# Larger lent weight ring, a reordered FFN pass schedule with more paired passes, and last-tile work overlapped with the paired FFN passes

A Trainium2 kernel in Tile, reviewed for correctness before it was run.

## The reference

~~~python
import jax, jax.numpy as jnp
from jax import lax
import numpy as np
D_MODEL = 1024
BATCH = 1
SEQ = 1024
DEPTH = 2
DEC_BATCH = 1
DEC_SEQ = 32
PAST_LEN = 256
CHUNK = 64
N_MIXERS = 2
N_SGU_LAYERS = (DEPTH + 1) // 2
N_POOL_LAYERS = DEPTH // 2
D_SGU = 2 * D_MODEL
SGU_GROUPS = 8
SGU_GROUP_DIM = D_SGU // SGU_GROUPS
SGU_LEN = 128
POOL_WINDOWS = (2, 4, 8, 16)
POOL_GROUPS = len(POOL_WINDOWS)
POOL_GROUP_DIM = D_MODEL // POOL_GROUPS
POOL_MAX_W = max(POOL_WINDOWS)
POOL_STATE = POOL_MAX_W - 1
D_FF = 4 * D_MODEL
N_MOD = 6
EPS = 1e-6
kernel_name = "hybrid_sgu_pool_stream_encoder_step"
def rmsnorm(x, g):
    xf = x.astype(jnp.float32)
    y = xf * lax.rsqrt(jnp.mean(xf * xf, axis=-1, keepdims=True) + EPS)
    return (y * g.astype(jnp.float32)).astype(x.dtype)
def sgu_chunk_mask():
    pos = jnp.arange(SGU_LEN)
    return (pos[None, :] // CHUNK) <= (pos[:, None] // CHUNK)
def sgu_mixer(h, w_in, g_v, w_s, b_s, w_out, T):
    bsz, L, _ = h.shape
    z = jax.nn.gelu(h @ w_in)
    u, v = jnp.split(z, 2, axis=-1)
    v = rmsnorm(v, g_v)
    vr = v.reshape(bsz, L // T, T, SGU_GROUPS, SGU_GROUP_DIM)
    w = w_s[:, :T, :T] * sgu_chunk_mask()[:T, :T].astype(w_s.dtype)
    s = jnp.einsum('gij,bnjgd->bnigd', w, vr)
    s = s + jnp.transpose(b_s[:, :T])[None, None, :, :, None]
    s = s.reshape(bsz, L, D_SGU)
    return (u * s) @ w_out, v
def pool_mixer(h_ext, n_out, w_grp, scale):
    bsz, L, _ = h_ext.shape
    hf = h_ext.astype(jnp.float32)
    csum = jnp.pad(jnp.cumsum(hf, axis=1), ((0, 0), (POOL_MAX_W, 0), (0, 0)))
    rows = jnp.arange(L - n_out, L)
    start = POOL_MAX_W + L - n_out
    outs = []
    for g, w in enumerate(POOL_WINDOWS):
        sl = slice(g * POOL_GROUP_DIM, (g + 1) * POOL_GROUP_DIM)
        win = csum[:, start:start + n_out, sl] - csum[:, start - w:start - w + n_out, sl]
        cnt = jnp.minimum(w, rows + 1).astype(jnp.float32)[None, :, None]
        outs.append(win / cnt)
    pooled = jnp.concatenate(outs, axis=-1) - hf[:, L - n_out:]
    pooled = pooled.astype(h_ext.dtype).reshape(bsz, n_out, POOL_GROUPS, POOL_GROUP_DIM)
    y = jnp.einsum('btgc,gcd->btgd', pooled, w_grp).reshape(bsz, n_out, D_MODEL)
    return y * scale
def trunk(x, c, pool_cache, g_norm, w_ada, b_ada, sgu_w_in, sgu_g_v, sgu_w_s, sgu_b_s,
          sgu_w_out, pool_w_grp, pool_scale, ffn_w_up, ffn_w_down):
    sample = pool_cache is not None
    L = x.shape[1]
    sgu_states, pool_states = [], []
    for i in range(DEPTH):
        mod = jax.nn.silu(c) @ w_ada[i] + b_ada[i]
        sh1, sc1, gt1, sh2, sc2, gt2 = jnp.split(mod[:, None, :], N_MOD, axis=-1)
        h = rmsnorm(x, g_norm[i, 0]) * (1 + sc1) + sh1
        j = i // N_MIXERS
        if i % N_MIXERS == 0:
            T = L if sample else SGU_LEN
            mix, v = sgu_mixer(h, sgu_w_in[j], sgu_g_v[j], sgu_w_s[j], sgu_b_s[j], sgu_w_out[j], T)
            if sample:
                sgu_states.append(v)
        else:
            h_ext = jnp.concatenate([pool_cache[j].astype(h.dtype), h], axis=1) if sample else h
            mix = pool_mixer(h_ext, L, pool_w_grp[j], pool_scale[j])
            pool_states.append(h_ext[:, h_ext.shape[1] - POOL_STATE:])
        x = x + gt1 * rmsnorm(mix, g_norm[i, 1])
        h = rmsnorm(x, g_norm[i, 2]) * (1 + sc2) + sh2
        f = jnp.square(jax.nn.relu(h @ ffn_w_up[i])) @ ffn_w_down[i]
        x = x + gt2 * rmsnorm(f, g_norm[i, 3])
    return x, sgu_states, pool_states
def setup_inputs(seed: int = 0) -> dict:
    key = jax.random.key(seed)
    ks = jax.random.split(key, 20)
    f32 = jnp.float32
    nrm = lambda k, shape, s=1.0: (jax.random.normal(k, shape, f32) * s)
    return {
        "x_prompt": nrm(ks[0], (BATCH, SEQ, D_MODEL)),
        "x_sample": nrm(ks[1], (DEC_BATCH, DEC_SEQ, D_MODEL)),
        "cache_pool": nrm(ks[2], (N_POOL_LAYERS, DEC_BATCH, POOL_STATE, D_MODEL)),
        "c_prompt": nrm(ks[3], (BATCH, D_MODEL)),
        "c_sample": nrm(ks[4], (DEC_BATCH, D_MODEL)),
        "g_norm": 1.0 + nrm(ks[5], (DEPTH, 4, D_MODEL), 0.05),
        "w_ada": nrm(ks[6], (DEPTH, D_MODEL, N_MOD * D_MODEL), 0.5 * D_MODEL ** -0.5),
        "b_ada": nrm(ks[7], (DEPTH, N_MOD * D_MODEL), 0.02),
        "sgu_w_in": nrm(ks[8], (N_SGU_LAYERS, D_MODEL, 2 * D_SGU), D_MODEL ** -0.5),
        "sgu_g_v": 1.0 + nrm(ks[9], (N_SGU_LAYERS, D_SGU), 0.05),
        "sgu_w_s": nrm(ks[10], (N_SGU_LAYERS, SGU_GROUPS, SGU_LEN, SGU_LEN), SGU_LEN ** -0.5),
        "sgu_b_s": 1.0 + nrm(ks[11], (N_SGU_LAYERS, SGU_GROUPS, SGU_LEN), 0.1),
        "sgu_w_out": nrm(ks[12], (N_SGU_LAYERS, D_SGU, D_MODEL), D_SGU ** -0.5),
        "pool_w_grp": nrm(ks[13], (N_POOL_LAYERS, POOL_GROUPS, POOL_GROUP_DIM, POOL_GROUP_DIM), POOL_GROUP_DIM ** -0.5),
        "pool_scale": 1.0 + nrm(ks[14], (N_POOL_LAYERS, D_MODEL), 0.1),
        "ffn_w_up": nrm(ks[15], (DEPTH, D_MODEL, D_FF), D_MODEL ** -0.5),
        "ffn_w_down": nrm(ks[16], (DEPTH, D_FF, D_MODEL), D_FF ** -0.5),
    }
def reference(x_prompt, x_sample, cache_pool, c_prompt, c_sample, g_norm, w_ada, b_ada,
              sgu_w_in, sgu_g_v, sgu_w_s, sgu_b_s, sgu_w_out, pool_w_grp, pool_scale,
              ffn_w_up, ffn_w_down):
    y_prompt, _, pool_p = trunk(x_prompt, c_prompt, None, g_norm, w_ada, b_ada, sgu_w_in,
                                sgu_g_v, sgu_w_s, sgu_b_s, sgu_w_out, pool_w_grp, pool_scale,
                                ffn_w_up, ffn_w_down)
    y_sample, sgu_s, pool_s = trunk(x_sample, c_sample, cache_pool, g_norm, w_ada, b_ada, sgu_w_in,
                                    sgu_g_v, sgu_w_s, sgu_b_s, sgu_w_out, pool_w_grp, pool_scale,
                                    ffn_w_up, ffn_w_down)
    state_pool_prompt = jnp.stack(pool_p, axis=0)
    state_sgu_sample = jnp.stack(sgu_s, axis=0)
    state_pool_sample = jnp.stack(pool_s, axis=0)
    return (y_prompt, y_sample, state_pool_prompt, state_sgu_sample, state_pool_sample)
_drawn_inputs = setup_inputs
def setup_inputs(seed=0):
    import zlib
    import numpy as np
    out = dict(_drawn_inputs(seed))
    spreads = {}
    factors = {}
    for name, (base, spread) in spreads.items():
        noise = np.random.default_rng([zlib.crc32(name.encode()), seed]).standard_normal(out[name].shape)
        drawn = base * np.exp(spread * noise) if base else spread * noise
        out[name] = __import__('jax').numpy.asarray(drawn.astype(out[name].dtype))
    for name, factor in factors.items():
        out[name] = (out[name] * factor).astype(out[name].dtype)
    return out
~~~

## The kernel before

This version passed the check below.

Parts that the change does not touch are left out, as marked.

~~~python
from collections import deque
from contextlib import ExitStack
import concourse.bass as bass
import concourse.tile as tile
from concourse import mybir
from concourse.masks import make_identity
from concourse._compat import with_exitstack
F32 = mybir.dt.float32
F32R = mybir.dt.float32r
AF = mybir.ActivationFunctionType
ALU = mybir.AluOpType
AX = mybir.AxisListType
P = 128
D = 1024
KB = D // P
SEQ = 1024
DEC = 32
SGU = 2048
FF = 4096
EPS = 1e-6
HALO = 16
NV = 2
TILES = [(0, 384, 0), (384, 384, 0), (768, 256, DEC)]
NT = len(TILES)
W_SLOTS = 16
LENT = 4
RAW_SLOTS = 3
WINDOWS = (2, 4, 8, 16)
@with_exitstack
def tile_stream_encoder_step(
    ctx: ExitStack,
    tc: tile.TileContext,
    x_prompt,
    x_sample,
    cache_pool,
# ... lines 36 to 54 left out
):
# ... lines 56 to 74 left out
    def pool(name, **kw):
        return ctx.enter_context(tc.tile_pool(name=name, bufs=1, reuse_waits="tile", **kw))
# ... lines 77 to 86 left out
    acc = [const.tile([P, KB, HALO + n], F32, name=f"acc{t}") for t, n in enumerate(ncol)]
    xd = [dram.tile([P, KB, n], F32, name=f"xd{t}") for t, n in enumerate(ncol)]
    vd = dram.tile([SEQ + DEC, SGU], F32, name="vd")
    LAST = [(0, 0, P), (P, 0, P), (ncol[-1] - P, P - DEC, DEC)]
    xtd = dram.tile([32, 4, KB, ncol[-1]], F32, name="xtd")
    ident = const.tile([P, P], F32, name="ident")
    make_identity(nc, ident)
    onesr = const.tile([P, P], F32R, name="ones")
    ones = onesr.bitcast(F32)
    quad = const.tile([P, 32], F32, name="quad")
# ... lines 97 to 99 left out
    part = const.tile([P, 4, NV, 8], F32, name="part")
    inv = const.tile([P, 32], F32, name="inv")
    epsT = const.tile([P, 1], F32, name="eps")
# ... lines 103 to 108 left out
    def room(part, t, name, dtype=F32):
        return work.tile([P, KB, ncol[t]], dtype, tag=f"h{part}{t}", bufs=1, name=name)
    def ps_up(name):
        return psum.tile([P, 512], F32, tag="pu", bufs=2, name=name)
    def ps_dn(name):
        return psum.tile([P, 512], F32, tag="pd", bufs=3, name=name)
    def ps_ms(name):
        return psum.tile([P, 512], F32, tag="pm", bufs=3, name=name)
    def t_m(name):
        return work.tile([P, 384], F32, tag="m", bufs=3, name=name)
    def t_c(name):
        return work.tile([P, 384], F32, tag="c", bufs=3, name=name)
    def t_hid(kind, name, dtype=F32R):
        return work.tile([P, 384], dtype, tag="h" + kind, bufs=5, name=name)
    def t_st(name):
        return work.tile([P, 4], F32, tag="st", bufs=6, name=name)
    junk1 = t_st("junk")[:, 0:1]
    def t_x(name, shape):
        return work.tile(shape, F32, tag="x3", bufs=3, name=name)
    def t_raw(name):
        return work.tile([P, 1024], F32, tag="raw", bufs=RAW_SLOTS, name=name)
# ... lines 130 to 143 left out
    vecs = [
        const.tile([P, sum(k for _, k in parts)], F32, name=f"vec{i}")
# ... lines 146 to 152 left out
    csil = const.tile([P, KB, NV], F32, name="csil")
    csil32 = work.tile([P, NV, 256], F32, tag="aa", bufs=2, name="csil32").rearrange(
# ... lines 155 to 178 left out
    mod = const.tile([P, 2, 48, NV], F32, name="mod")
# ... lines 180 to 184 left out
    coef = const.tile([P, 2, 4, NV, 8], F32, name="coef")
    stream = []
    witem = {}
    def add_w(key, ap, shape, kind="w"):
        stream.append((kind, key, ap, shape))
    def add_ada(l, j):
        sl, q = j // 2, j % 2
        ada_last[(l, sl)] = len(stream)
        stream.append(
            (
                "ada",
                (l, sl, q),
                w_ada[l][q * 512 : (q + 1) * 512, sl * 256 : (sl + 1) * 256].rearrange(
                    "(k p) f -> p k f", p=P
                ),
                (4, 256),
            )
        )
    ada_last = {}
    slots = deque(range(LENT - W_SLOTS, LENT))
    slots.rotate(LENT)
    lent = {"left": LENT, "called": False}
    held = {}
    ring = []
    def w_tile(name, key=None):
        i = slots.popleft()
        if key is None:
            slots.append(i)
        else:
            held.setdefault(key, []).append(i)
        if i < 0:
            dtype = F32 if key is None else F32R
            return work.tile([P, 1024], dtype, tag="W", bufs=W_SLOTS - LENT, name=name)
        dtype = F32 if key is None else F32R
        if ring[:1] != [dtype]:
            ring[:] = dtype, work.tile([P, LENT * 1024], dtype, tag="R", bufs=1, name=f"ring{len(ring)}")
        return ring[1][:, i * 1024 : (i + 1) * 1024]
    def w_free(key):
        for i in held.pop(key):
            if i >= 0 and lent["called"]:
                lent["left"] -= 1
# ... lines 226 to 281 left out
    def w_chunk(n):
        l, c, tiles, m = passes[n]
        for j in range(4 * m):
            f = 4 * c + j
            add_w(
                ("up", n, j),
                ffn_w_up[l][:, f * P : (f + 1) * P].rearrange("(k p) f -> p k f", p=P),
                (8, P),
                ("one", "two")[j % 2] if tiles == PAIR else "w",
            )
        w = 256 // m
        for q in range(4 * m):
            add_w(
                ("dn", n, q),
                ffn_w_down[l][c * 512 : (c + m) * 512, q * w : (q + 1) * w].rearrange(
                    "(j p) d -> p j d", p=P
                ),
                (4 * m, w),
            )
    every = list(range(NT))
    PAIR = every[:2]
    passes = [(0, c, [0], 2) for c in (0, 2)]
    passes += [(0, c, [1], 1) for c in (0, 1)]
    passes += [(0, c, PAIR, 1) for c in range(4, 8)]
    passes += [(0, 2, [1], 2)]
    passes += [(0, c, [NT - 1], 2) for c in (0, 2, 4, 6)]
    passes += [(1, c, [0], 2) for c in (0, 2)]
    passes += [(1, c, [1], 1) for c in range(4)]
    passes += [(1, c, PAIR, 1) for c in range(4, 8)]
    passes += [(1, c, [NT - 1], 2) for c in (0, 2, 4, 6)]
    LEND_AT = ("up", 0, 0)
    rest = []
    def some_ada(n):
        for _ in range(min(n, len(rest))):
            add, l, j = rest.pop(0)
            add(l, j)
    for b in range(3):
        add_x(b)
    for q in range(4):
# ... lines 321 to 323 left out
        if q == 0:
            for b in range(3, 6):
                add_x(b)
    first_ada = len(stream)
    for q in range(4):
        add_w(*v_item(1, q))
        if q < 3:
            add_x(6 + q)
    rest += [(add_ada, 0, j) for j in range(16, 40)] + [(add_wide, 0, j) for j in range(40, 48)]
    some_ada(8)
    for p in range(2, 4):
        w_vpiece(p)
        some_ada(8)
    rest += [(add_wide, 1, j) for j in (*range(8, 16), *range(8), *range(16, 48))]
    mixes = [((0, 1), every), ((2, 3), every), ((4, 5), every[:1]), ((6, 7), every[:1])]
    mixes += [((4, 5), every[1:]), ((6, 7), every[1:])]
    for n in range(len(mixes)):
        w_groups(n)
        if n < 2:
            some_ada(8)
    for n, (l, c, tiles, m) in enumerate(passes):
        w_chunk(n)
        if tiles == PAIR:
            some_ada((6, 2)[l])
        elif l == 0 and tiles == [0]:
            some_ada(4)
    some_ada(99)
    worder = [s[1] for s in stream if s[0] in ("w", "one", "two")]
    wpos = {k: i for i, k in enumerate(worder)}
    for _, key, _, _ in [s for s in stream if s[0] == "two"]:
        for x in ("A1", "A22", "S31", "S24"):
            wpos[("up", key[1], key[2] // 2, x)] = wpos[key]
    raws = {}
    loads = {}
    state = {"issued": 0, "next": 0, "raw": 0, "used": 0, "folds": 0}
    deferred = []
    def in_raw(k):
        kind, key = stream[k][:2]
        return kind != "x" and not (kind == "ada" and k < first_ada)
    x_rows = [
        room("h", t, f"x_rows{t}")
        .rearrange("p k n -> p (k n)")
        .rearrange("p (b k n) -> p b k n", k=KB, n=P if t < NT - 1 else 32)
        for t in range(NT)
    ]
    junk = room("l", NT - 1, "xsq")
    def issue():
        while state["issued"] < len(stream):
# ... lines 372 to 394 left out
            raws[k] = r
            loads[key] = i.ins
            state["issued"] += 1
    def w_pair(key, w=1024):
        names = ["_".join(map(str, (x, *key))) for x in ("wh", "wl")]
        if w == 512:
            x = w_tile(names[0], key)
# ... lines 402 to 404 left out
        return witem[key]
    def w_split(key, r, w=1024):
        wh, wl = w_pair(key, w)
        act(out=wh, in_=r, func=AF.Copy)
        tt(out=wl, in0=r, in1=wh.bitcast(F32), op=ALU.subtract)
    def quads(n, j, r1, r2):
        a11, a12, a21, a22 = r1[:, :512], r1[:, 512:], r2[:, :512], r2[:, 512:]
        key = lambda x: ("up", n, j // 2, x)
        def first():
            w_split(key("A1"), r1)
            w_split(key("A22"), a22, 512)
        def second():
            tt(out=a22, in0=a21, in1=a22, op=ALU.add)
            tt(out=a21, in0=a11, in1=a21, op=ALU.subtract)
            w_split(key("S31"), r2)
        def third():
            tt(out=a11, in0=a22, in1=a11, op=ALU.subtract)
            tt(out=a12, in0=a12, in1=a11, op=ALU.subtract)
            state["raw"] -= 1
            w_split(key("S24"), r1)
            state["raw"] -= 1
        subs.extend([(3, first), (2, second), (2, third)])
    subs = deque()
    def do_w(key, r):
        wh, wl = w_pair(key)
        if key == LEND_AT:
            w_call()
        if key == ("v", 0, 0):
            act(out=wh[:, :512], in_=r[:, :512], func=AF.Copy)
            late_hi.append(lambda: act(out=wh[:, 512:], in_=r[:, 512:], func=AF.Copy))
        else:
            act(out=wh, in_=r, func=AF.Copy)
        if key[:2] == ("v", 0):
            late_lo.append(lambda: tt(out=wl, in0=r, in1=wh.bitcast(F32), op=ALU.subtract))
        else:
            last_lo[key] = tt(out=wl, in0=r, in1=wh.bitcast(F32), op=ALU.subtract)
    late_lo = deque()
    late_hi = []
# ... lines 443 to 494 left out
    def do_ada(l, sl, q, r, w):
        nq = w // 128
        if q == 0:
            aas = [
                work.tile([P, 512], F32, tag="aa", bufs=2, name=f"aa{l}_{sl}_{w}_{i}")
# ... lines 500 to 558 left out
    def x_turn(b, r):
        t = b // 3
        c0 = (b - 3 * t) * P
        for half in range(2):
# ... lines 563 to 567 left out
            src = pt.rearrange("p (a b) -> p a b", a=4)
            if half == 0 or t == 0:
                nc.vector.tensor_copy(dst, src)
            else:
                act(out=dst, in_=src, func=AF.Copy)
    x_turns = deque()
    def do_x(b, r):
# ... lines 575 to 578 left out
            x_turn(b, r)
        else:
            x_turns.append(lambda: x_turn(b, r))
    def stream_ready():
        k = state["next"]
        if k >= len(stream):
            return False
        if subs:
            return len(slots) >= subs[0][0]
        return len(slots) >= {"w": 2, "one": 3, "two": 3}.get(stream[k][0], 0)
    def stream_step():
        if not subs and stream[state["next"]][0] == "one":
            issue()
            state["next"] += 1
        k = state["next"]
        kind, key, ap, shape = stream[k]
        issue()
        run_deferred()
        if kind == "two":
            if not subs:
                quads(key[1], key[2], raws.pop(k - 1), raws.pop(k))
            subs.popleft()[1]()
            if not subs:
                state["next"] += 1
            issue()
            return
        r = raws.pop(k)
        if kind == "w":
            do_w(key, r)
# ... lines 608 to 664 left out
    def weave(streams=1):
        if streams:
            n = 0
            run_deferred()
            while n < streams and stream_ready() and not stream_waits():
                stream_step()
                n += 1
        while time["dve"] < time["pe"] and fillers:
            if not pull():
                break
    def finish(tag):
        while any(f[0] == tag for f in fillers):
            pull(True)
    def spread(t, ss, tag, out, dg):
        npr, nsm = TILES[t][1], TILES[t][2]
        blk = [(c * P, P) for c in range(npr // P)] + ([(npr, nsm)] if nsm else [])
        nb = len(blk)
        ms, r0, q = t_st(f"ms_{tag}"), t_st(f"r0_{tag}"), t_st(f"q_{tag}")
        ts(ms[:, :nb], ss[:, :nb], 1.0 / D, EPS, op0=ALU.mult, op1=ALU.add)
        act(out=r0[:, :nb], in_=ms[:, :nb], func=AF.Sqrt)
        nc.vector.reciprocal(out=r0[:, :nb], in_=r0[:, :nb])
        tt(out=q[:, :nb], in0=r0[:, :nb], in1=r0[:, :nb], op=ALU.mult)
        stt(out=q[:, :nb], in0=q[:, :nb], scalar=-0.5, in1=ms[:, :nb], op0=ALU.mult, op1=ALU.mult)
        stt(out=r0[:, :nb], in0=q[:, :nb], scalar=1.5, in1=r0[:, :nb], op0=ALU.add, op1=ALU.mult)
        yield False
        for b, (c0, w) in enumerate(blk):
            act(out=dg[:w, c0 : c0 + w], in_=ident[:w, :w], func=AF.Copy, scale=r0[:w, b : b + 1])
        yield False
        pb = ps_ms(f"pb_{tag}")
        for b, (c0, w) in enumerate(blk):
            mm(pb[:, c0 : c0 + w], ones[:w, :], dg[:w, c0 : c0 + w], start=True, stop=True)
        out.append(pb)
        yield False
    class Stat:
        def __init__(self, t, tag, split=True):
            self.t, self.tag, self.n, self.split = t, tag, ncol[t], split
        def square(self, k, src=None):
            if k == 0:
                self.sq = room("l", self.t, f"sq_{self.tag}")
            sq = self.sq
            w = 1 if src is None else 2
            act(
                out=sq[:, k, :] if w == 1 else sq[:, k : k + 2, :],
                in_=A(self.t, k) if w == 1 else src,
                func=AF.Square,
            )
            if w == 1:
                for j in [k - 1] if k < 7 else [6, 7] if self.split else [6]:
                    if j == 1 and not self.split:
                        stt(
                            out=sq[:, 0, :],
                            in0=sq[:, 0, :],
                            scalar=epsT,
                            in1=sq[:, j, :],
                            op0=ALU.add,
                            op1=ALU.add,
                        )
                    elif j > 0:
                        tt(out=sq[:, 0, :], in0=sq[:, 0, :], in1=sq[:, j, :], op=ALU.add)
            else:
                for j in [k - 2] if k < 6 else [4, 6]:
                    if j > 0:
                        tt(out=sq[:, 0:2, :], in0=sq[:, 0:2, :], in1=sq[:, j : j + 2, :], op=ALU.add)
                if k == 6:
                    tt(out=sq[:, 0, :], in0=sq[:, 0, :], in1=sq[:, 1, :], op=ALU.add)
            if k + w == KB and self.split:
                self.parts = [
                    work.tile([P, 384], F32R, tag=g, bufs=3, name=f"s{g}_{self.tag}") for g in "cm"
                ]
                a, b = (x[:, : self.n] for x in self.parts)
                act(out=a, in_=sq[:, 0, :], func=AF.Identity, bias=epsT)
                stt(
                    out=b,
                    in0=sq[:, 0, :],
                    scalar=epsT,
                    in1=a.bitcast(F32),
                    op0=ALU.add,
                    op1=ALU.subtract,
                )
        def finish(self, out):
            n = self.n
            yield 1.2
            pn = ps_ms(f"pn_{self.tag}")
            for i, x in enumerate(self.parts):
                mm(pn[:, :n], onesr, x[:, :n], start=i == 0, stop=i == 1)
            tick(0.4)
            q = t_m(f"q_{self.tag}")[:, :n]
            r = work.tile([P, 384], F32, tag="rr", bufs=2, name=f"r_{self.tag}")[:, :n]
            act(out=r, in_=pn[:, :n], func=AF.Abs_reciprocal_sqrt, scale=1.0 / D)
            act(out=q, in_=r, func=AF.Square)
            yield 2.5
            stt(out=q, in0=pn[:, :n], scalar=-0.5 / D, in1=q, op0=ALU.mult, op1=ALU.mult)
            stt(out=r, in0=q, scalar=1.5, in1=r, op0=ALU.add, op1=ALU.mult)
            out.append(r)
            yield False
    def residual(st, l, cf, tag, out, store=True, stat=True, loads=None, r=None):
        t = st.t
        n = ncol[t]
        xos = {}
        def load(k2):
            xos[k2] = t_x(f"xo_{tag}_{k2}", [P, 2, n])
            i = nc.sync.dma_start(xos[k2], xd[t][:, 2 * k2 : 2 * k2 + 2, :])
            if loads is not None:
                loads.append(i.ins)
        if r is None:
            got = []
            yield from st.finish(got)
            r = got[0]
        st2 = Stat(t, tag + "x")
        for half in range(2):
            for k2 in (2 * half, 2 * half + 1):
                load(k2)
            for k2 in (2 * half, 2 * half + 1):
                for k in (2 * k2, 2 * k2 + 1):
                    for c0, w, v in segs[t]:
                        a = A(t, k, c0, w)
                        stt(
                            out=a,
                            in0=a,
                            scalar=coef[:, l, cf, v, k : k + 1],
                            in1=r[:, c0 : c0 + w],
                            op0=ALU.mult,
# ... lines 787 to 790 left out
                tt(out=a, in0=a, in1=xos[k2], op=ALU.add)
                if stat:
                    st2.square(2 * k2, a)
                yield k2 % 2 == 0
        if store:
            nc.sync.dma_start(xd[t], acc[t][:, :, HALO:])
        out.append(st2)
    def modulate(st, l, cf, sh, keep=False):
        t = st.t
        got = []
        yield from st.finish(got)
        yield from apply(t, l, cf, sh, got[0])
    def apply(t, l, cf, sh, r, keep=False):
        hh[t] = room("h", t, f"hh{l}_{cf}_{t}", F32R)
        hl[t] = room("l", t, f"hl{l}_{cf}_{t}", F32R)
# ... lines 806 to 1020 left out
    rv = const.tile([P, 9], F32, name="rv")
# ... lines 1022 to 1032 left out
    def last_normed():
# ... lines 1034 to 1042 left out
        for half in range(2):
            x = work.tile([P, 384], F32R, tag="rr", bufs=2, name=f"hs{half}")[:, : 8 * DEC].rearrange(
# ... lines 1045 to 1086 left out
    def flush():
        while pending:
            pending.pop(0)()
    def split(dst_hi, dst_lo, src, n):
        act(out=dst_hi[:, :n], in_=src[:, :n], func=AF.Copy)
        tt(out=dst_lo[:, :n], in0=src[:, :n], in1=dst_hi[:, :n].bitcast(F32), op=ALU.subtract)
    def accumulate(t, d, ps, first):
        n = ncol[t]
        if first:
# ... lines 1096 to 1105 left out
    sgu = sgu_stack.enter_context(tc.tile_pool(name="sgu", bufs=1, reuse_waits="tile"))
    def sgu_group(g):
        wt = sgu.tile([P, P], F32, tag="wt", bufs=2, name=f"wt{g}")
        with tc.issue_after(loads[("v", 2, 3)]):
            nc.sync.dma_start(wt, sgu_w_s[0, g])
        bb = sgu.tile([P, P], F32, tag="bs", bufs=2, name=f"bs{g}")
# ... lines 1112 to 1119 left out
    def sgu_item(p, t, mix, after):
# ... lines 1121 to 1208 left out
        def down():
            for d in range(KB):
# ... lines 1211 to 1217 left out
                accumulate(t, d, ps, gs[0] == 0)
                if d == 0 and after is not None:
                    st = Stat(t, f"rs_{t}")
                if after is not None:
                    st.square(d)
                if last and d % 4 == 3:
                    for g in gs:
                        w_finish(("o", p, g, d // 4))
                weave(d % 2)
            if after is not None:
                after(st)
        for j in range(4):
            up(gs[j // 2], j % 2)
            if j % 2 == 1:
                gate(gs[j // 2])
            weave()
            if j == 0:
                flush()
        pending.append(down)
    more_hid = [None, 0]
    def take_hid(name, many):
        if not many:
            more_hid[:] = [None, 0]
        else:
            i = more_hid[1]
            more_hid[1] += 1
            if i % 10 >= 5:
                if more_hid[0] is None:
                    assert not lent["left"]
                    more_hid[0] = work.tile([P, 5, 2, 384], F32R, tag="R", bufs=1, name="fx" + name)
                return more_hid[0][:, i % 5, 0], more_hid[0][:, i % 5, 1]
        return t_hid("h", "fh" + name), t_hid("l", "fl" + name)
    def ffn_item(p, t, after):
        l, c, tiles, m = passes[p]
        last = t == tiles[-1]
        n = ncol[t]
        hid = []
        def up(j):
# ... lines 1256 to 1265 left out
        def down():
            for d in range(KB):
# ... lines 1268 to 1278 left out
                if after is not None:
                    st.square(d)
                    if l == 1 and t == NT - 1:
                        scale_last(d)
                        if d < len(LAST):
                            turn_x(d)
                        if d in (2, 4, 6):
                            turn_last(d - 2)
                            turn_last(d - 1)
                if last and (d + 1) * m % 2 == 0:
                    w_finish(("dn", p, d * m // 2))
                weave((d + 1) * m % 2 == 0)
            if after is not None:
                after(st)
        for j in range(4 * m):
            up(j)
            weave()
            if j == 0:
                flush()
                if tiles == [1] and c == 0:
                    singles.append(l)
                if l == 1 and c + m == 8 and last and t == NT - 1:
                    load_last()
        if m > 1:
            down()
        else:
            pending.append(down)
    def pair_item(p, after, ends):
        l, c, tiles, _ = passes[p]
        n = ncol[0]
        hid = {t: [None] * 4 for t in tiles}
        made = [0]
        def keep(t, j, r, src=None):
            if src is None:
                src = r
            act(out=r, in_=src, func=AF.Relu)
            act(out=r, in_=r, func=AF.Square)
            name = f"{l}_{c}_{t}_{j}"
            if made[0] < 5:
                a, b = t_hid("h", "fh" + name), t_hid("l", "fl" + name)
            else:
                x = work.tile([P, 768], F32R, tag="x3", bufs=3, name="fx" + name)
                a, b = x[:, :n], x[:, n:]
            made[0] += 1
            split(a, b, r, n)
            hid[t][j] = a, b
        def parts(x):
            if x > 0:
                return combo[x]
            t, k0 = {-11: (1, 0), -21: (1, HK), -22: (0, HK)}[x]
            return [(hh[t][:, k0 + k, :], hl[t][:, k0 + k, :]) for k in range(HK)]
        def quad_product(ps, jp, w, x, first):
            key, at = w
            wh, wl = need_w(("up", p, jp, key))
            tick(12 * (0.004 + n / 2265.0))
            for k, (rh, rl) in enumerate(parts(x)):
                o = slice(at + k * P, at + (k + 1) * P)
                mm(ps[:, :n], wh[:, o], rh, start=first and k == 0, stop=False, skip_group_check=True)
                mm(ps[:, :n], wh[:, o], rl, start=False, stop=False, skip_group_check=True)
                mm(ps[:, :n], wl[:, o], rh, start=False, stop=k == HK - 1, skip_group_check=True)
# ... lines 1339 to 1346 left out
        def up(jp):
# ... lines 1348 to 1381 left out
            weave()
        def term(wh, wl, t, j, d):
            o = j * 256 + (d % 2) * P
            a, b = hid[t][j]
            return wh[:, o : o + P], wl[:, o : o + P], a[:, :n], b[:, :n]
        def down():
            sts = {}
            for q in range(4):
                wh, wl = need_w(("dn", p, q))
                for t in tiles:
                    two = [(d, ps_dn(f"pg{l}_{c}_{t}_{d}")) for d in (2 * q, 2 * q + 1)]
                    wait = 3 if q == 0 and t == tiles[-1] else 4
                    for part in (range(wait), range(wait, 4)):
                        for d, ps in two if wait < 4 else ():
                            products(ps, n, [term(wh, wl, t, j, d) for j in part], (part[0], 4))
                    for d, ps in two:
                        if wait == 4:
                            products(ps, n, [term(wh, wl, t, j, d) for j in range(4)])
                        accumulate(t, d, ps, False)
                        if t in ends:
                            if d == 0:
                                sts[t] = Stat(t, f"rf{l}_{t}")
                            sts[t].square(d)
                        if d % 2 == 1 and t == tiles[-1]:
                            w_finish(("dn", p, q))
                        weave(d % 2)
            for t in ends:
                after(sts[t])
        up(0)
        up(1)
        if passes[p + 1][2] != PAIR:
            fillers.append(late_norm.pop())
        down()
    last_ps = {}
    def rows_last(part, name):
        x = room(part, 0, name).rearrange("p k n -> p (k n)")
        return x.rearrange("p (b d) -> p b d", d=D)
    def load_last():
        last_ps["raw"] = rows_last("l", "xraw")
        for i, (c0, r0, nr) in enumerate(LAST):
            for r in range(r0, r0 + nr, 32):
                nc.sync.dma_start(
                    last_ps["raw"][r : r + 32, i].rearrange("p (j m) -> p j m", m=32),
                    xtd[:, :, :, c0 + r : c0 + r + 32].rearrange("s a k m -> s (a k) m"),
                )
# ... lines 1427 to 1434 left out
    def scale_last(d):
        t = NT - 1
        for c0, w, v in segs[t]:
            a = A(t, d, c0, w)
            act(out=a, in_=a, func=AF.Copy, scale=coef[:, 1, 3, v, d : d + 1])
    def turn_last(d):
        half = d // 4
        for i, (c0, _, _) in enumerate(LAST):
            if d % 4 == 0:
                take = ps_up if half == 0 and i < 2 else (ps_ms if half == 0 or i < 2 else ps_dn)
                last_ps[(i, half)] = take(f"yT{i}_{half}")
            nc.tensor.transpose(
                last_ps[(i, half)][:, (d % 4) * P : (d % 4 + 1) * P], A(NT - 1, d, c0, P), ident
            )
    def mix_to_ffn(st, l):
        t = st.t
        out = []
        need_ada(l, 2)
        if l == 0 and t == NT - 1:
            got = []
            yield from st.finish(got)
            def rest():
                yield from residual(st, l, 1, f"r1_{l}_{t}", out, r=got[0])
                yield from modulate(out[0], l, 2, 3)
            late_norm.append((f"ffn0_{t}", rest()))
            fillers.append(("combos", combos()))
            return
        yield from residual(st, l, 1, f"r1_{l}_{t}", out, store=l == 0 or t < NT - 1)
        if l == 1 and t == NT - 1:
            for a in range(4):
                nc.sync.dma_start(xtd[:, a], acc[t][32 * a : 32 * a + 32, :, HALO:])
        need_ada(l, 4)
        if l == 1 and t == NT - 1:
            got = []
            yield from out[0].finish(got)
            late_norm.append((f"ffn1_{t}", apply(t, 1, 2, 3, got[0])))
            fillers.append(("combos", combos()))
            return
        yield from modulate(out[0], l, 2, 3)
    late_norm = []
    singles = []
    combo = {}
    HK = KB // 2
    def both(t, k):
        return hh[t][:, k : k + 2, :].bitcast(F32), hl[t][:, k : k + 2, :].bitcast(F32)
    def t_two(name):
        return t_x(name, [P, 768]).rearrange("p (k n) -> p k n", k=2)
    def keep_parts(x, out):
        for i, (h, l) in enumerate(out):
            act(out=h, in_=x[:, i, :], func=AF.Copy)
            tt(out=l, in0=x[:, i, :], in1=h.bitcast(F32), op=ALU.subtract)
    def combos():
        while lent["left"] or not singles:
            yield 1.0
        singles.clear()
        units = []
        for tag, n in (("R", 5), ("hh2", 3), ("hl2", 3)):
            x = work.tile([P, n, 2, 384], F32R, tag=tag, bufs=1, name=f"combo_{tag}")
            units += [(x[:, i, 0], x[:, i, 1]) for i in range(n)]
        units.append(
            (
                work.tile([P, 384], F32R, tag="rr", bufs=2, name="combo_rr"),
                late.tile([P, 384], F32R, tag="wg", bufs=1, name="combo_wg"),
            )
        )
        for i in (2, 3, 4):
            combo[i] = units[4 * i - 8 : 4 * i - 4]
        combo[1] = [(hh[0][:, k], hl[0][:, k]) for k in range(HK)]
        for k in (0, 2):
            x, y, z = (t_two(f"combo_{v}{k}") for v in "xyz")
            tt(out=x, in0=both(0, k)[0], in1=both(0, k)[1], op=ALU.add)
            tt(out=y, in0=both(0, HK + k)[0], in1=both(0, HK + k)[1], op=ALU.add)
            yield True
            tt(out=z, in0=y, in1=x, op=ALU.subtract)
            keep_parts(z, combo[3][k : k + 2])
            yield True
            tt(out=z, in0=both(1, k)[0], in1=both(1, k)[1], op=ALU.add)
            tt(out=x, in0=x, in1=z, op=ALU.subtract)
            keep_parts(x, combo[1][k : k + 2])
            yield True
            tt(out=y, in0=y, in1=x, op=ALU.subtract)
            keep_parts(y, combo[2][k : k + 2])
            yield True
            tt(out=z, in0=both(1, HK + k)[0], in1=both(1, HK + k)[1], op=ALU.add)
            tt(out=z, in0=z, in1=y, op=ALU.subtract)
            keep_parts(z, combo[4][k : k + 2])
            yield False
    def to_ffn0(st):
        fillers.append((f"ffn0_{st.t}", mix_to_ffn(st, 0)))
    for p, (gs, tiles) in enumerate(mixes):
        mix = {g: sgu_group(g) for g in gs}
        for t in tiles:
            sgu_item(p, t, mix, to_ffn0 if gs[-1] == 7 else None)
    sgu_stack.close()
    late = pool("late")
    pool_ext = {}
    def to_pool(st):
        t = st.t
        n = ncol[t]
        npr, nsm = TILES[t][1], TILES[t][2]
        def run():
            need_ada(0, 5)
            out = []
            yield from residual(st, 0, 3, f"r2_0_{t}", out)
            need_ada(1, 1)
            got = []
            yield from out[0].finish(got)
            r = got[0]
            if nsm:
                ext = t_m("ext")
                pool_ext["e"] = ext.rearrange("p (k c) -> p k c", k=KB)
                for half in range(2):
                    cr = t_x(f"cache{half}", [P, 512])
                    nc.sync.dma_start(cr[:15, :], cache_pool[0, 0, :, half * 512 : (half + 1) * 512])
                    pt = ps_ms(f"cacheT{half}")
# ... lines 1550 to 1601 left out
            for src, w, dst0, nm in parts:
                for g in range(4):
# ... lines 1604 to 1623 left out
                    if first:
# ... lines 1625 to 1630 left out
                        tt(
                            out=dst[:, :, 0:win],
                            in0=cur[:, :, HALO : HALO + win],
                            in1=hsrc[:, :, 0:win],
                            op=ALU.subtract,
                        )
                    o = win if first else 0
                    stt(
                        out=dst[:, :, o:],
                        in0=body[:, :, o:],
                        scalar=1.0 / win,
                        in1=hsrc[:, :, o:],
                        op0=ALU.mult,
                        op1=ALU.subtract,
                    )
                    yield g != 3
            sp = Stat(t, f"rp_{t}")
            for g in range(4):
                yield 0.5
                tick(8 * (0.01 + n / 1220.0))
                if g % 2 == 0:
                    wg = t_x(f"wg{t}_{g}", [P, 2, 256])
                else:
                    wg = late.tile([P, 2, 256], F32, tag="wg", bufs=1, name=f"wg{t}_{g}")
                nc.sync.dma_start(wg, pool_w_grp[0, g].rearrange("(k p) d -> p k d", p=P))
                pss = []
                for e in range(2):
                    ps = ps_dn(f"pp{t}_{g}_{e}")
                    for k in range(2):
                        mm(ps[:, :n], wg[:, k, e * P : (e + 1) * P], A(t, 2 * g + k), start=k == 0, stop=k == 1)
                    pss.append(ps)
                for e in range(2):
                    d = 2 * g + e
                    act(out=A(t, d), in_=pss[e][:, :n], func=AF.Copy, scale=pscale[:, d : d + 1])
                    sp.square(d)
            yield from mix_to_ffn(sp, 1)
        fillers.append((f"ffn1_{t}", run()))
# ... lines 1668 to 1691 left out
    def store_out(t, queue, ks):
        col0, npr, _ = TILES[t]
        y = y_prompt[0, col0 : col0 + npr, :].rearrange("(i m) c -> m i c", m=32)
        for k in ks:
# ... lines 1696 to 1699 left out
            yield 5.0
    def to_out(st):
        t = st.t
        col0, npr, nsm = TILES[t]
# ... lines 1704 to 1706 left out
        if nsm:
            blocks.append((npr, nsm, y_sample[0]))
        def last():
            turn_last(KB - 2)
            pn = ps_dn("pn_last")
# ... lines 1712 to 1780 left out
_INS = [
# ... lines 1782 to 1785 left out
_OUTS = [
# ... lines 1787 to 1792 left out
def kernel(**inputs):
# ... lines 1794 to 1802 left out
    for name in _INS:
        a = _np.ascontiguousarray(inputs[name])
        arrays[f"in_{name}_dram"] = a
        args.append(
            nc.dram_tensor(
# ... lines 1808 to 1810 left out
    for i, (shape, dtype) in enumerate(_OUTS):
        dt = _mybir.dt.from_np(_np.dtype(dtype))
        args.append(nc.dram_tensor(f"out_{i}_dram", shape, dt, kind="ExternalOutput").ap())
# ... lines 1814 to 1818 left out
~~~

## The change

The change widens the share of FFN chunks that tiles 0 and 1 run through the seven-product paired scheme: five chunks in layer 0 and six in layer 1, up from four each. To make room, the lent region grows from four to six weight slots, so it holds eight combination or hidden units. The weight sums of a quad are formed in a new order so that no step needs more than two slots. In layer 1 the combinations are built before the last tile's pool stage. That stage then runs as filler beside the paired passes, with a compact sum-of-squares that stays out of the tile-2 rooms.

~~~diff
--- before.py
+++ after.py
@@ -22,9 +22,9 @@
 NV = 2
 TILES = [(0, 384, 0), (384, 384, 0), (768, 256, DEC)]
 NT = len(TILES)
 W_SLOTS = 16
-LENT = 4
+LENT = 6
 RAW_SLOTS = 3
 WINDOWS = (2, 4, 8, 16)
 @with_exitstack
 def tile_stream_encoder_step(
@@ -201,9 +201,9 @@
             )
         )
     ada_last = {}
     slots = deque(range(LENT - W_SLOTS, LENT))
-    slots.rotate(LENT)
+    slots.rotate(LENT + 4)
     lent = {"left": LENT, "called": False}
     held = {}
     ring = []
     def w_tile(name, key=None):
@@ -299,16 +299,15 @@
                 (4 * m, w),
             )
     every = list(range(NT))
     PAIR = every[:2]
-    passes = [(0, c, [0], 2) for c in (0, 2)]
-    passes += [(0, c, [1], 1) for c in (0, 1)]
-    passes += [(0, c, PAIR, 1) for c in range(4, 8)]
-    passes += [(0, 2, [1], 2)]
+    passes = [(0, 0, [0], 2), (0, 2, [0], 1)]
+    passes += [(0, c, [1], 1) for c in range(3)]
+    passes += [(0, c, PAIR, 1) for c in range(3, 8)]
     passes += [(0, c, [NT - 1], 2) for c in (0, 2, 4, 6)]
-    passes += [(1, c, [0], 2) for c in (0, 2)]
-    passes += [(1, c, [1], 1) for c in range(4)]
-    passes += [(1, c, PAIR, 1) for c in range(4, 8)]
+    passes += [(1, 0, [0], 2)]
+    passes += [(1, c, [1], 1) for c in range(2)]
+    passes += [(1, c, PAIR, 1) for c in range(2, 8)]
     passes += [(1, c, [NT - 1], 2) for c in (0, 2, 4, 6)]
     LEND_AT = ("up", 0, 0)
     rest = []
     def some_ada(n):
@@ -343,11 +342,11 @@
             some_ada(8)
     for n, (l, c, tiles, m) in enumerate(passes):
         w_chunk(n)
         if tiles == PAIR:
-            some_ada((6, 2)[l])
-        elif l == 0 and tiles == [0]:
-            some_ada(4)
+            some_ada((5, 2)[l])
+        elif l == 0 and tiles != [NT - 1] and c > 0:
+            some_ada(c + 1 if tiles == [1] else 2)
     some_ada(99)
     worder = [s[1] for s in stream if s[0] in ("w", "one", "two")]
     wpos = {k: i for i, k in enumerate(worder)}
     for _, key, _, _ in [s for s in stream if s[0] == "two"]:
@@ -411,20 +410,25 @@
         a11, a12, a21, a22 = r1[:, :512], r1[:, 512:], r2[:, :512], r2[:, 512:]
         key = lambda x: ("up", n, j // 2, x)
         def first():
             w_split(key("A1"), r1)
-            w_split(key("A22"), a22, 512)
         def second():
-            tt(out=a22, in0=a21, in1=a22, op=ALU.add)
-            tt(out=a21, in0=a11, in1=a21, op=ALU.subtract)
-            w_split(key("S31"), r2)
+            tt(out=a11, in0=a11, in1=a21, op=ALU.subtract)
+            tt(out=a21, in0=a21, in1=a22, op=ALU.add)
+            wh, wl = w_pair(key("S31"))
+            for at, x in ((512, a21), (0, a11)):
+                w = slice(at, at + 512)
+                act(out=wh[:, w], in_=x, func=AF.Copy)
+                tt(out=wl[:, w], in0=x, in1=wh[:, w].bitcast(F32), op=ALU.subtract)
         def third():
             tt(out=a11, in0=a22, in1=a11, op=ALU.subtract)
             tt(out=a12, in0=a12, in1=a11, op=ALU.subtract)
-            state["raw"] -= 1
             w_split(key("S24"), r1)
             state["raw"] -= 1
-        subs.extend([(3, first), (2, second), (2, third)])
+        def fourth():
+            w_split(key("A22"), a22, 512)
+            state["raw"] -= 1
+        subs.extend([(2, first), (2, second), (2, third), (1, fourth)])
     subs = deque()
     def do_w(key, r):
         wh, wl = w_pair(key)
         if key == LEND_AT:
@@ -584,9 +588,9 @@
         if k >= len(stream):
             return False
         if subs:
             return len(slots) >= subs[0][0]
-        return len(slots) >= {"w": 2, "one": 3, "two": 3}.get(stream[k][0], 0)
+        return len(slots) >= {"w": 2, "one": 2, "two": 2}.get(stream[k][0], 0)
     def stream_step():
         if not subs and stream[state["next"]][0] == "one":
             issue()
             state["next"] += 1
@@ -695,11 +699,36 @@
             mm(pb[:, c0 : c0 + w], ones[:w, :], dg[:w, c0 : c0 + w], start=True, stop=True)
         out.append(pb)
         yield False
     class Stat:
-        def __init__(self, t, tag, split=True):
-            self.t, self.tag, self.n, self.split = t, tag, ncol[t], split
+        def __init__(self, t, tag, split=True, small=False):
+            self.t, self.tag, self.n, self.split, self.small = t, tag, ncol[t], split, small
+        def square_small(self, k, src):
+            n, w = self.n, 1 if src is None else 2
+            src = A(self.t, k) if src is None else src
+            if k == 0:
+                self.sum = work.tile([P, 384], F32, tag="rr", bufs=2, name=f"sum_{self.tag}")[:, :n]
+            if k == 0 and w == 1:
+                act(out=self.sum, in_=src, func=AF.Square)
+                return
+            x = t_x(f"sqx_{self.tag}_{k}", [P, w, n])
+            act(out=x if w == 2 else x[:, 0], in_=src, func=AF.Square)
+            if k == 0:
+                tt(out=self.sum, in0=x[:, 0], in1=x[:, 1], op=ALU.add)
+            else:
+                for i in range(w):
+                    tt(out=self.sum, in0=self.sum, in1=x[:, i], op=ALU.add)
+            if k + w == KB:
+                x = work.tile([P, 2, n], F32R, tag="x3", bufs=3, name=f"sx_{self.tag}")
+                self.parts = [x[:, 0], x[:, 1]]
+                self.split_sum(self.sum)
+        def split_sum(self, sq):
+            a, b = (x[:, : self.n] for x in self.parts)
+            act(out=a, in_=sq, func=AF.Identity, bias=epsT)
+            stt(out=b, in0=sq, scalar=epsT, in1=a.bitcast(F32), op0=ALU.add, op1=ALU.subtract)
         def square(self, k, src=None):
+            if self.small:
+                return self.square_small(k, src)
             if k == 0:
                 self.sq = room("l", self.t, f"sq_{self.tag}")
             sq = self.sq
             w = 1 if src is None else 2
@@ -730,18 +759,9 @@
             if k + w == KB and self.split:
                 self.parts = [
                     work.tile([P, 384], F32R, tag=g, bufs=3, name=f"s{g}_{self.tag}") for g in "cm"
                 ]
-                a, b = (x[:, : self.n] for x in self.parts)
-                act(out=a, in_=sq[:, 0, :], func=AF.Identity, bias=epsT)
-                stt(
-                    out=b,
-                    in0=sq[:, 0, :],
-                    scalar=epsT,
-                    in1=a.bitcast(F32),
-                    op0=ALU.add,
-                    op1=ALU.subtract,
-                )
+                self.split_sum(sq[:, 0, :])
         def finish(self, out):
             n = self.n
             yield 1.2
             pn = ps_ms(f"pn_{self.tag}")
@@ -756,9 +776,9 @@
             stt(out=q, in0=pn[:, :n], scalar=-0.5 / D, in1=q, op0=ALU.mult, op1=ALU.mult)
             stt(out=r, in0=q, scalar=1.5, in1=r, op0=ALU.add, op1=ALU.mult)
             out.append(r)
             yield False
-    def residual(st, l, cf, tag, out, store=True, stat=True, loads=None, r=None):
+    def residual(st, l, cf, tag, out, store=True, stat=True, loads=None, r=None, small=False):
         t = st.t
         n = ncol[t]
         xos = {}
         def load(k2):
@@ -769,9 +789,9 @@
         if r is None:
             got = []
             yield from st.finish(got)
             r = got[0]
-        st2 = Stat(t, tag + "x")
+        st2 = Stat(t, tag + "x", small=small)
         for half in range(2):
             for k2 in (2 * half, 2 * half + 1):
                 load(k2)
             for k2 in (2 * half, 2 * half + 1):
@@ -1234,8 +1254,9 @@
             if j == 0:
                 flush()
         pending.append(down)
     more_hid = [None, 0]
+    spare_hid = []
     def take_hid(name, many):
         if not many:
             more_hid[:] = [None, 0]
         else:
@@ -1296,8 +1317,10 @@
             if j == 0:
                 flush()
                 if tiles == [1] and c == 0:
                     singles.append(l)
+                    if l == 1:
+                        fillers.appendleft(("combos", combos()))
                 if l == 1 and c + m == 8 and last and t == NT - 1:
                     load_last()
         if m > 1:
             down()
@@ -1315,8 +1338,10 @@
             act(out=r, in_=r, func=AF.Square)
             name = f"{l}_{c}_{t}_{j}"
             if made[0] < 5:
                 a, b = t_hid("h", "fh" + name), t_hid("l", "fl" + name)
+            elif made[0] < 7:
+                a, b = spare_hid[made[0] - 5]
             else:
                 x = work.tile([P, 768], F32R, tag="x3", bufs=3, name="fx" + name)
                 a, b = x[:, :n], x[:, n:]
             made[0] += 1
@@ -1409,8 +1434,9 @@
                 after(sts[t])
         up(0)
         up(1)
         if passes[p + 1][2] != PAIR:
+            finish(f"ffn{l}_{NT - 1}")
             fillers.append(late_norm.pop())
         down()
     last_ps = {}
     def rows_last(part, name):
@@ -1449,31 +1475,25 @@
     def mix_to_ffn(st, l):
         t = st.t
         out = []
         need_ada(l, 2)
-        if l == 0 and t == NT - 1:
-            got = []
-            yield from st.finish(got)
-            def rest():
-                yield from residual(st, l, 1, f"r1_{l}_{t}", out, r=got[0])
-                yield from modulate(out[0], l, 2, 3)
-            late_norm.append((f"ffn0_{t}", rest()))
-            fillers.append(("combos", combos()))
-            return
-        yield from residual(st, l, 1, f"r1_{l}_{t}", out, store=l == 0 or t < NT - 1)
-        if l == 1 and t == NT - 1:
+        last = t == NT - 1
+        yield from residual(st, l, 1, f"r1_{l}_{t}", out, store=l == 0 or not last, small=l == 1 and last)
+        if l == 1 and last:
             for a in range(4):
                 nc.sync.dma_start(xtd[:, a], acc[t][32 * a : 32 * a + 32, :, HALO:])
         need_ada(l, 4)
-        if l == 1 and t == NT - 1:
+        if last:
             got = []
             yield from out[0].finish(got)
-            late_norm.append((f"ffn1_{t}", apply(t, 1, 2, 3, got[0])))
-            fillers.append(("combos", combos()))
+            late_norm.append((f"ffn{l}_{t}", apply(t, l, 2, 3, got[0])))
+            if l == 0:
+                fillers.append(("combos", combos()))
             return
         yield from modulate(out[0], l, 2, 3)
     late_norm = []
     singles = []
+    combined = []
     combo = {}
     HK = KB // 2
     def both(t, k):
         return hh[t][:, k : k + 2, :].bitcast(F32), hl[t][:, k : k + 2, :].bitcast(F32)
@@ -1487,17 +1507,12 @@
         while lent["left"] or not singles:
             yield 1.0
         singles.clear()
         units = []
-        for tag, n in (("R", 5), ("hh2", 3), ("hl2", 3)):
+        for tag, n in (("R", 8), ("hh2", 3), ("hl2", 3)):
             x = work.tile([P, n, 2, 384], F32R, tag=tag, bufs=1, name=f"combo_{tag}")
             units += [(x[:, i, 0], x[:, i, 1]) for i in range(n)]
-        units.append(
-            (
-                work.tile([P, 384], F32R, tag="rr", bufs=2, name="combo_rr"),
-                late.tile([P, 384], F32R, tag="wg", bufs=1, name="combo_wg"),
-            )
-        )
+        spare_hid[:] = [units.pop(0) for _ in range(2)]
         for i in (2, 3, 4):
             combo[i] = units[4 * i - 8 : 4 * i - 4]
         combo[1] = [(hh[0][:, k], hl[0][:, k]) for k in range(HK)]
         for k in (0, 2):
@@ -1518,8 +1533,9 @@
             tt(out=z, in0=both(1, HK + k)[0], in1=both(1, HK + k)[1], op=ALU.add)
             tt(out=z, in0=z, in1=y, op=ALU.subtract)
             keep_parts(z, combo[4][k : k + 2])
             yield False
+        combined.append(1)
     def to_ffn0(st):
         fillers.append((f"ffn0_{st.t}", mix_to_ffn(st, 0)))
     for p, (gs, tiles) in enumerate(mixes):
         mix = {g: sgu_group(g) for g in gs}
@@ -1534,9 +1550,15 @@
         npr, nsm = TILES[t][1], TILES[t][2]
         def run():
             need_ada(0, 5)
             out = []
-            yield from residual(st, 0, 3, f"r2_0_{t}", out)
+            r = []
+            small = t == NT - 1
+            if small:
+                yield from st.finish(r)
+                while len(combined) < 2:
+                    yield 1.0
+            yield from residual(st, 0, 3, f"r2_0_{t}", out, r=r[0] if r else None, small=small)
             need_ada(1, 1)
             got = []
             yield from out[0].finish(got)
             r = got[0]
@@ -1643,9 +1665,9 @@
                         op0=ALU.mult,
                         op1=ALU.subtract,
                     )
                     yield g != 3
-            sp = Stat(t, f"rp_{t}")
+            sp = Stat(t, f"rp_{t}", small=small)
             for g in range(4):
                 yield 0.5
                 tick(8 * (0.01 + n / 1220.0))
                 if g % 2 == 0:
~~~

## The check

The check is the build for the chip, then a run in the instruction-level simulator with its race detector on. The run must end, and the outputs must be finite and agree with the reference within bounds. The ways it can end:

A. it passes
B. a data race: two accesses to the same memory (SBUF, PSUM or DRAM) that nothing orders, a PSUM bank conflict among them
C. a semaphore race: a wait that different increments can meet, or an increment or clear that is not ordered with a wait and can change what the wait sees
D. deadlock or hang: instructions wait on each other for ever, whether the build finds the cycle, the simulator stops, or the run times out
E. NaN or inf turns up in an output or on the way
F. wrong values: finite, but they differ from the reference by more than the check allows
G. a read of memory that was never written or still holds another tile's data, or an access out of bounds
H. the build refuses the kernel: no space, an operand or instruction that the hardware rules do not allow, or a check of the builder such as low-precision accumulation
I. the chip stops the program with an error

## The review, before the run

**Space.** Tag W drops to 10 slots of 4 KiB and R grows to 6 × 4 KiB, so the sum stays 64 KiB. `("R", 8)` needs 8·2·384 = 6144 floats, exactly `LENT * 1024`. The `hh2` and `hl2` units need 3·2·384 = 2304 = 8·288. That gives 14 units: two become `spare_hid` and twelve fill `combo[2..4]`. Safe.

**Pass coverage.**
- Layer 0: tile 0 gets chunks 0–1, 2, then 3–7. Tile 1 gets 0, 1, 2, then 3–7.
- Layer 1: tiles 0 and 1 each get 0–1, then 2–7.
- Every tile starts at c = 0 and no chunk repeats.

**Ada budget.** Forty items remain after the mixes. Layer 0 takes 2+2+3 plus 5·5 = 32, as before. The last 8 fall in layer 1's pairs, so `need_ada(1, 4)` is met at the same point.

**Weight algebra.** `second` makes a11 = A11−A21 (S3) and a21 = A21+A22 (S1), stored at 0 and 512 as before. `third` computes a22 − S3 = A21+A22−A11 = S2, then A12−S2 = S4. a22 survives for `fourth`. The two `state["raw"]` decrements remain, each after its raw tile's last read.

**Slots after lending (10).** A pending m = 1 `down` holds 4 pairs = 8, and the next up pair or `A1` takes the last 2. This is tight but enough, provided `up(0)` flushes before it asks for another quad part. The old code had the same need: 8+3 of 12, with the next 2 not fitting. A whole quad needs 7.

**Ring dtype.** Unkeyed tiles look confined to early ada, because `x_rows` gives the x blocks their own room. With `rotate(LENT + 4)`, a0–a3 take W slots and a4–a9 the F32 ring. The switch to F32R then happens once. By pass 0's sixth hidden block all R holders are freed, so `assert not lent["left"]` holds.

**Rooms of tile 2 in layer 1.** `combo_hh2` and `combo_hl2` live through every paired `up`. The three Stats in that window (r2, rp, r1) are `small`, so they avoid `room("l", 2)`. `apply` runs only after the final `up(1)`, through `late_norm`.

**Tag x3 (3 slots).** The pair now holds one `fx`, not three. The residual holds two `xos`. `sqx` is first written after `xos[k2]` was last read, so it gets that slot. `sx` is held across `yield 1.2` with only `fx` beside it. `combos` needs three, and `while len(combined) < 2` keeps the last tile's loads out until it ends.

**Tag rr (2).** `r` and `sum` overlap. The next `r` waits for the older one, whose reads are already traced. `combo_rr` is gone.

**PSUM.** The filler takes two `pd` tiles per pool group and frees them without a yield. A pair's `down` has at most one pending tile at its weave.

**Filler order.** `appendleft` puts `combos` ahead of the waiting pool filler, so a forced pull makes progress. `finish(f"ffn{l}_{NT - 1}")` guarantees `late_norm` is filled. This assumes `fillers` is a deque and that layer 0's `combos` filler exists by the first pair.

**square_small.** Every element of `sum` and `x` is written before it is read, and eps is still added once in `split_sum`.

**Numerics.** More chunks use the seven-product form, so rounding grows slightly.

**Least trusted.** The pool window loop and the pair's `up` are partly unseen, and they now interleave. If the window buffers use tile 2's rooms, or need three x3 slots, or if the pair's `up` needs all three `m` slots while `ext` is held, the build would report a slot cycle. The cut to exactly one `fx` suggests two free x3 slots were counted as needed.

Chances: A 67%, B 4%, C 1%, D 10%, E 1%, F 6%, G 4%, H 6%, I 1%.

Forecast: A.

## The result

The version passed the check. It also gave the right result on a Trainium2 chip.

## An earlier try

An earlier version of this change deadlocked:

~~~text
DeadlockException: Deadlock detected!
Tile ring2_288 (needed by I-289, InstActivation from kernel.py::437) is waiting for a slot of tag 'R' of pool 'work' (bufs=1); all of that tag's slots are held by ring0_133.
Tile raw25_290 (needed by I-291, InstDMACopy from kernel.py::393) is waiting for a slot of tag 'raw' of pool 'work' (bufs=3); all of that tag's slots are held by raw15_149, raw20_159, raw7_138.
If the tiles on a line above must be live at the same time, raise bufs= for their tag or give some of them another tag.
  line 1836, in kernel: with _tile.TileContext(nc) as tc:
~~~

From that version to this one:

~~~diff
--- before.py
+++ after.py
@@ -196,19 +196,19 @@
                 (l, sl, q),
                 w_ada[l][q * 512 : (q + 1) * 512, sl * 256 : (sl + 1) * 256].rearrange(
                     "(k p) f -> p k f", p=P
                 ),
                 (4, 256),
             )
         )
     ada_last = {}
     slots = deque(range(LENT - W_SLOTS, LENT))
-    slots.rotate(LENT)
+    slots.rotate(LENT + 4)
     lent = {"left": LENT, "called": False}
     held = {}
     ring = []
     def w_tile(name, key=None):
         i = slots.popleft()
         if key is None:
             slots.append(i)
         else:
             held.setdefault(key, []).append(i)
~~~

## Which parts matter

Each of these was run through the same check:

- the change without its part at lines 26 to 310 (from `LENT = 4`) of the kernel before: was refused by the build ("AssertionError:  /   line 661, in pull: step = next(f[1]) /   line 1689, in run: yield from mix_to_ffn(sp, 1)")
- the change without its part at lines 1491 to 1647 (from `for tag, n in (("R", 5), ("hh2", 3), ("hl2", 3)):`) of the kernel before: was refused by the build ("IndexError: list index out of range /   line 1694, in run_ffn: pair_item(p, after, ends) /   line 1436, in pair_item: up(1)")

## Why

**The ring and its rotation.** The earlier try decides this place. It differed in one line, `slots.rotate(LENT)`, and it deadlocked.

A lent slot is a slice of one tile, `work.tile([P, LENT * 1024], dtype, tag="R", bufs=1, ...)`. A change of dtype asks for a new ring tile, and that tile needs every reader of the old one to be done.

The tool's names `raw7`, `raw15`, `raw20` and `raw25` fit stream positions. Three x blocks, then four ada items before each `v` weight, with three more x blocks after the first weight, put the four weights at exactly 7, 15, 20 and 25. The early ada items then sit at 3–6, 11–14, 16–19 and 21–24. That makes sixteen, one full turn of the sixteen slots.

- With `rotate(6)` the first six ada items, at 3–6, 11 and 12, fill the F32 ring. After the full turn the first keyed weight, at 7, draws slots 0 and 1 and asks for the F32R ring.
- In code order, the holder `ring0_133` is written first, the waiter `ring2_288` comes next, and the ring's readers at 11 and 12 come after the waiter. So the activation waits for a tile whose last readers lie behind it.
- With `rotate(LENT + 4)` the four items at 3–6 take W slots, and the ring holds 11–14, 16 and 17. The weights at 7 and 15 draw W slots again. The weight at 20 is the first to draw the ring, behind all six readers.
- The version before was safe because its four ring slots held exactly the items at 3–6.

**Pass list and ada budget.** New passes and new counts spend 2+2+3+25 = 32 ada blocks in layer 0. That reaches layer 1's block 39, the last that shift and scale of the second norm need.

Without lines 26 to 310, which also takes back `LENT` and the rotation, the old passes run under the new counts and spend 2+2+20+3 = 27. The build then stopped with an AssertionError under `yield from mix_to_ffn(sp, 1)`. A failed `need_ada(l, 4)` fits this count, but the innermost frame is not printed.

**Hidden blocks of a pair.** With two tiles and two blocks each, `up(0)` makes four and `up(1)` makes four more. `made` values 5 and 6 use `spare_hid[made[0] - 5]`, and only one block falls to x3. The run without lines 1491 to 1647 ended in "IndexError: list index out of range" under `up(1)`, as an empty `spare_hid` would.

**Sizes.** `("R", 8)` needs 8·2·384 = 6144 floats, which is `LENT * 1024`. Fourteen units serve two spare blocks and twelve combination parts. One unit more would be larger than the ring and would enlarge the tag's slot; whether SBUF has space for that is not shown (not run).

**Rooms of tile 2.** The combinations occupy `hh2` and `hl2` during layer 1's pairs. `square_small` keeps the statistics in `rr` and x3. `apply` waits in `late_norm` until the last pair's `up(1)`, and `finish(f"ffn{l}_{NT - 1}")` makes sure it is there. A non-small `Stat` here would ask for `room("l", 2)` while the combinations still need it (not run).

**Order of fillers.** `while len(combined) < 2` and `appendleft` put layer 1's combinations before the last tile's residual and pool work. The effect of removing either alone is not run.

**Weight sums.** `second` no longer overwrites a22, so `fourth` can still split it. Both raw decrements follow the last read of the tile they release.

**Not settled.** What kept the ring's later readers from running ahead is not shown. How near x3, `m` and the ten weight slots come to running out is not shown either.

## On a chip

The result states that the version gave the right result on a Trainium2 chip, so basic correctness there is reported. Nothing shown tells whether the added overlap made it faster, or whether other inputs stay as close with more chunks in the seven-product form. The matmuls in the pair's `quad_product` use `skip_group_check=True`, and the Trainium skill's page "PSUM — Partial Sum Buffer" says an accumulation-group mistake gives wrong numbers without an error, so comparison with a reference remains the guard on the chip.

## The review in hindsight

The forecast was right. What carried it was counting: 6144 floats against the ring, fourteen units, 32 ada blocks in layer 0, and one `fx` block per pair. The ablations bear on two of these. With the pass list, `LENT` and the rotation taken back together, the ada count falls to 27 and the build stops, and without the part that fills `spare_hid` the build stops in `up(1)`.

One step is true but stops short: "The switch to F32R then happens once." That also holds for the two ring tiles in the earlier try's message, `ring0` and `ring2`, and that version deadlocked. The review placed a0–a3 and a4–a9 correctly, but did not compare the position of the last F32 reader with that of the first F32R writer. The exact positions needed left-out lines. Still, the code shown has one ring tile with `bufs=1`, a sixteen-slot turn, and a `+ 4` that had to have a reason, so the question could have been put.

The review gave least trust to the pool stage interleaved with the pair's `up`. No run shown ended in a slot cycle there, while the ring start-up was the place that had deadlocked.

## What to carry to other kernels

When several logical slots are slices of one tile, the tile is released only after the last reader of any slice. When such a ring grows, list the readers of the old contents and the first writer of the new ones in code order, and check that no reader falls behind that writer. When a pass schedule changes, recount the side work paid out along it against each point that needs it, since here the new counts under the old schedule were refused by the build.
